# A change to a kernel

A Trainium2 kernel in Tile. Each change is traced through the code before it is run; then its result is given, and at the end why.

## The inputs

From the reference program:

~~~python
D_MODEL = 1024
BATCH = 1
SEQ = 256
DEPTH = 2
HEAD_DIM = 64
EPS = 1e-6
N_BRANCH = 3
CONV_WIDTH = D_MODEL
CONV_KERNEL = 31
RET_HEADS = 4
RET_QK_DIM = D_MODEL // RET_HEADS
RET_V_DIM = 2 * RET_QK_DIM
RET_CHUNK = 128
RET_THETA = 10000.0
ATTN_HEADS = D_MODEL // HEAD_DIM
ATTN_KV_HEADS = 4
ATTN_WINDOW = 128
ATTN_BLOCK = 128
ROPE_THETA = 500000.0
ROPE_DIM = HEAD_DIM // 4
IN_SPLITS = (
    2 * CONV_WIDTH,
    CONV_WIDTH,
    RET_HEADS * RET_QK_DIM,
    RET_HEADS * RET_QK_DIM,
    RET_HEADS * RET_V_DIM,
    RET_HEADS * RET_V_DIM,
    ATTN_HEADS * HEAD_DIM,
    ATTN_KV_HEADS * HEAD_DIM,
    ATTN_KV_HEADS * HEAD_DIM,
    ATTN_HEADS * HEAD_DIM,
    N_BRANCH * D_MODEL,
)
IN_WIDTH = sum(IN_SPLITS)
D_MIX = D_MODEL
N_Q_HEADS = 8
N_KV_HEADS = 2
GQA_GROUP = N_Q_HEADS // N_KV_HEADS
D_ATTN = N_Q_HEADS * HEAD_DIM
D_KV = N_KV_HEADS * HEAD_DIM
WINDOW = 128
ATT_BLOCK = 128
N_BUCKETS = 32
MAX_DISTANCE = 128
D_CONV = D_MIX // 4
CONV_WIDTH_2 = 3
def setup_inputs(seed=0):
    out = dict(first_inputs(seed))
    for name, value in second_inputs(seed + 1).items():
        if name != "x":
            out[name + "_2"] = value
    return out
def setup_inputs(seed=0):
    import zlib
    import numpy as np
    out = dict(_drawn_inputs(seed))
    spreads = {}
    factors = {'conv_b': 4.766,
     'conv_ln_g': 7.603,
     'conv_ln_b': 8.0,
     'q_norm_g': 8.0,
     'k_norm_g': 8.0,
     'attn_sink': 8.0,
     'norm1_g_2': 6.029,
     'norm2_g_2': 8.0,
     'q_norm_g_2': 8.0,
     'k_norm_g_2': 8.0,
     'attn_sink_2': 22.073,
     'sgu_b_2': 8.0,
     'out_norm_g_2': 6.944}
    for name, (base, spread) in spreads.items():
        noise = np.random.default_rng([zlib.crc32(name.encode()), seed]).standard_normal(out[name].shape)
        drawn = base * np.exp(spread * noise) if base else spread * noise
        out[name] = __import__('jax').numpy.asarray(drawn.astype(out[name].dtype))
    for name, factor in factors.items():
        out[name] = (out[name] * factor).astype(out[name].dtype)
    return out
~~~

## The kernel

This version passes the check below. Parts that the changes do not touch are left out, as marked.

~~~python
import math
from contextlib import ExitStack, nullcontext
import concourse.bass as bass
import concourse.tile as tile
from concourse import mybir
from concourse._compat import with_exitstack
F32 = mybir.dt.float32
F32R = mybir.dt.float32r
BF16 = mybir.dt.bfloat16
U32 = mybir.dt.uint32
I32 = mybir.dt.int32
AF = mybir.ActivationFunctionType
ALU = mybir.AluOpType
AX = mybir.AxisListType
PSUM = bass.MemoryType.PSUM
DRAM = bass.MemoryType.DRAM
P = 128
T = 256
D = 1024
KT = 8
DEPTH = 2
EPS = 1e-6
NEG = -1e30
RET_H = 4
LEAD = 420
MIX_ORDER = "0s12c3"
ORDER = False
PEER_NS, PEER_NI, ACT_T, AHEAD = 40, 12, 0, 2
UNORM = 2
HOLD, MARK = 2, 7
RAW_BUFS, HI_BUFS, LO_BUFS = 2, 3, 2
CONV_FIRST, CONV_STEP, TAPS, ADA_FIRST = 14, 4, 5, 38
W_IN_SLABS = (["ak", "av"] + [f"{n}{i}" for n in ("aq", "ag", "rq", "rk") for i in range(4)]
              + [f"{n}{i}" for n in ("cv", "rv", "rg") for i in range(8)]
              + [f"{n}{i}" for n in ("cg", "g0_", "g1_", "g2_") for i in range(4)])
@with_exitstack
def two_blocks_kernel(ctx: ExitStack, tc: tile.TileContext, ins: dict, out: bass.AP, stages=None):
    nc = tc.nc
    stages = stages or (("h", 0), ("h", 1), ("m", 0), ("p", 0), ("m", 1), ("p", 1))
    glob = ctx.enter_context(tc.tile_pool(name="glob", bufs=1))
    wpool = ctx.enter_context(tc.tile_pool(name="wpool", bufs=2))
    def const(name, shape, dt=F32, src=None, pool=glob):
        t = pool.tile(shape, dt, tag=name, name=name, bufs=1)
        nc.sync.dma_start(t, ins[name] if src is None else src)
        return t
    ident = const("ident", [P, P])
    ones_d = glob.tile([P, P], F32, tag="ones_d", name="ones_d")
    nc.vector.memset(ones_d, 1.0 / D)
    eps_c = glob.tile([P, 1], F32, tag="eps_c", name="eps_c")
    nc.vector.memset(eps_c, EPS)
    xT = glob.tile([P, KT, T], F32, tag="xT", name="xT")
    with tc.high_priority(offset=4 * LEAD):
        for k2 in range(KT // 2):
            nc.sync.dma_start(xT[:, 2 * k2:2 * k2 + 2, :], ins["xT"][:, 2 * k2:2 * k2 + 2, :])
    upool = ctx.enter_context(tc.tile_pool(name="upool", bufs=1))
    rinv = glob.tile([P, T], F32, tag="rinv", name="rinv")
    h_hi = glob.tile([P, KT, T], F32R, tag="h_hi", name="h_hi")
    h_lo = glob.tile([P, KT, T], F32R, tag="h_lo", name="h_lo")
    uid = [0]
    def nm(base):
        uid[0] += 1
        return f"{base}_{uid[0]}"
    def split(hi, lo, src):
        return nc.scalar.copy(hi, src), nc.vector.tensor_tensor(lo, src, hi.bitcast(F32), op=ALU.subtract)
    after = [None, None, 0, 0]
    def slab(src):
        with tc.high_priority(offset=LEAD):
            raw = wpool.tile([P, KT, 256], F32, tag="raw", name=nm("raw"), bufs=RAW_BUFS)
            nc.sync.dma_start(raw, src)
            hi = wpool.tile([P, KT, 256], F32R, tag="hi", name=nm("hi"), bufs=HI_BUFS)
            lo = wpool.tile([P, KT, 256], F32R, tag="lo", name=nm("lo"), bufs=LO_BUFS)
            with ExitStack() as es:
                after[2] += 1
                if after[0] is not None and HOLD < after[2] < HOLD + 5:
                    es.enter_context(tc.issue_after(after[0]))
                    es.enter_context(tc.issue_after(after[1]))
                nc.scalar.copy(hi, raw)
                nc.vector.tensor_tensor(lo, raw, hi.bitcast(F32), op=ALU.subtract)
        return hi, lo
    def mm_T(ps, w, act, k0=0, k1=KT):
        wh, wl = w
        ah, al = act
        for ct in range(2):
            c = slice(ct * P, (ct + 1) * P)
            for kt in range(k0, k1):
                s, e = kt == k0, kt == k1 - 1
                nc.tensor.matmul(ps[:, ct, :], wh[:, kt, c], ah[:, kt, :], start=s, stop=False)
                nc.tensor.matmul(ps[:, ct, :], wh[:, kt, c], al[:, kt, :], start=False, stop=False)
                m = nc.tensor.matmul(ps[:, ct, :], wl[:, kt, c], ah[:, kt, :], start=False, stop=e)
        return m
    def mm_R(ps, w, act):
        wh, wl = w
        ah, al = act
        for tt in range(2):
            c = slice(tt * P, (tt + 1) * P)
            for kt in range(KT):
                nc.tensor.matmul(ps[:, tt, :], ah[:, kt, c], wh[:, kt, :], start=kt == 0, stop=False)
                nc.tensor.matmul(ps[:, tt, :], ah[:, kt, c], wl[:, kt, :], start=False, stop=False)
                nc.tensor.matmul(ps[:, tt, :], al[:, kt, c], wh[:, kt, :], start=False, stop=kt == KT - 1)
    def u_tiles(dt=F32R):
        return [upool.tile([P, KT, T], dt, tag=t, name=nm(t)) for t in ("uh", "ul")]
    def rsqrt_wide(tmp, v, scale, r=None):
        t = tmp()
        r = tmp() if r is None else r
        nc.scalar.activation(t, v, AF.Sqrt, bias=eps_c, scale=scale)
        nc.vector.reciprocal(r, t)
        nc.vector.tensor_scalar(t, v, -0.5 * scale, -0.5 * EPS, op0=ALU.mult, op1=ALU.add)
        nc.vector.tensor_tensor(t, t, r, op=ALU.mult)
        nc.vector.tensor_tensor(t, t, r, op=ALU.mult)
        nc.vector.scalar_tensor_tensor(r, t, 1.5, r, op0=ALU.add, op1=ALU.mult)
        return r
    def rsqrt_small(pool, v, n, scale=1.0):
        ve, y, t = [pool.tile([P, 8], F32, tag=f"rs{i}", name=nm(f"rs{i}"))[:, :n] for i in range(3)]
        nc.vector.tensor_scalar(ve, v, scale, EPS, op0=ALU.mult, op1=ALU.add)
        nc.vector.tensor_scalar(y.bitcast(I32), ve.bitcast(I32), 1, None, op0=ALU.logical_shift_right)
        nc.vector.tensor_scalar(y.bitcast(I32), y.bitcast(I32), -1.0, float(0x5F3759DF), op0=ALU.mult, op1=ALU.add)
        for _ in range(3):
            nc.vector.scalar_tensor_tensor(t, ve, -0.5, y, op0=ALU.mult, op1=ALU.mult)
            nc.vector.tensor_tensor(t, t, y, op=ALU.mult)
            nc.vector.scalar_tensor_tensor(y, t, 1.5, y, op0=ALU.add, op1=ALU.mult)
        return y
    class Norm:
        def __init__(self, stage, ps, tmp, rt):
            self.ps, self.tmp, self.rt = ps, tmp, rt
            self.g, self.shift = gain(*stage)
            self.u = u_tiles()
        def acc(self, k2):
            with tc.high_priority(offset=LEAD + 100):
                self._acc(k2)
        def end(self):
            with tc.high_priority(offset=LEAD + 100):
                self._end()
            return self.u
        def _acc(self, k2):
            sq = self.tmp()
            nc.scalar.activation(sq, xT[:, 2 * k2:2 * k2 + 2, :], AF.Square)
            for k in range(2):
                nc.tensor.matmul(self.ps, ones_d, sq[:, k, :], start=(k2 == 0 and k == 0),
                                 stop=(k2 == KT // 2 - 1 and k == 1))
            for kt in (2 * k2, 2 * k2 + 1):
                g = self.g[:, kt:kt + 1]
                hi = self.u[0][:, kt, :]
                nc.scalar.activation(hi, xT[:, kt, :], AF.Copy, scale=g)
                nc.vector.scalar_tensor_tensor(self.u[1][:, kt, :], xT[:, kt, :], g, hi.bitcast(F32),
                                               op0=ALU.mult, op1=ALU.subtract)
        def _end(self):
            g, shift = self.g, self.shift
            r = rsqrt_wide(self.rt, self.ps, 1.0, rinv)
            for k2 in range(KT // 2):
                h = self.tmp()
                for k in range(2):
                    kt = 2 * k2 + k
                    nc.vector.scalar_tensor_tensor(h[:, k, :], xT[:, kt, :], g[:, kt:kt + 1], r,
                                                   op0=ALU.mult, op1=ALU.mult)
                    if shift is None:
                        a, d = split(h_hi[:, kt, :], h_lo[:, kt, :], h[:, k, :])
                    else:
                        sh = shift[:, kt:kt + 1]
                        a = nc.scalar.activation(h_hi[:, kt, :], h[:, k, :], AF.Identity, bias=sh)
                        d = nc.vector.scalar_tensor_tensor(h_lo[:, kt, :], h[:, k, :], sh, h_hi[:, kt, :].bitcast(F32),
                                                           op0=ALU.add, op1=ALU.subtract)
                    if kt == MARK:
                        after[:3] = [a.ins, d.ins, 0]
    def shift_bias(ps, pool, w, sh2):
        for ct in range(2):
            for kt in range(KT):
                for i in range(2):
                    nc.tensor.matmul(ps[:, ct, 0:2], w[i][:, kt, ct * P:(ct + 1) * P], sh2[:, kt, :],
                                     start=kt == 0 and i == 0, stop=kt == KT - 1 and i == 1)
        b = pool.tile([P, 2], F32, tag="sb", name=nm("sb"))
        nc.vector.tensor_reduce(b, ps[:, :, 0:2], axis=AX.X, op=ALU.add)
        return b
    rbc = rinv[:, None, :].to_broadcast([P, 2, T])
    def head_norm_R(pool, p, n, tag, nb, sqtag, sqb):
        qn = pool.tile([P, n, 64], F32, tag=tag, name=nm("qn"), bufs=nb)
        nc.scalar.copy(qn, p)
        sq = pool.tile([P, n, 64], F32, tag=sqtag, name=nm("hsq"), bufs=sqb)
        nc.scalar.activation(sq, qn, AF.Square)
        ss = pool.tile([P, 8], F32, tag="hss", name=nm("hss"))
        nc.vector.tensor_reduce(ss[:, :n], sq, axis=AX.X, op=ALU.add)
        r = rsqrt_small(pool, ss[:, :n], n, 1.0 / 64)
        nc.vector.tensor_tensor(qn, qn, r[:, :, None].to_broadcast([P, n, 64]), op=ALU.mult)
        return qn
    drp = ctx.enter_context(tc.tile_pool(name="drp", bufs=1, space=DRAM))
    h_layers = [l for k, l in stages if k == "h"]
    stages_m = [l for k, l in stages if k == "m"]
    if stages_m:
        tb_dram = [drp.tile([P, 383], F32, tag=f"tb{h}", name=f"tb{h}") for h in range(8)]
        g_dram = [drp.tile([13, P, T, 8], F32, tag=f"gd{i}", name=f"gd{i}") for i in range(DEPTH)]
    mods = {}
    if stages_m:
        for l in stages_m:
            mods[l] = glob.tile([P, 48], F32, tag=f"mod{l}", name=f"mod{l}")
            nc.sync.dma_start(mods[l], ins["b_ada"][l])
    gains = {}
    for k, l in stages:
        src = {"h": "norm_g", "m": "norm1_g", "p": "norm2_g"}[k]
        gains[k, l] = glob.tile([P, KT], F32, tag=f"gain{k}{l}", name=f"gain{k}{l}")
# ... lines 199 to 202 left out
    def gain(k, l):
        g = gains[k, l]
        if k == "h":
            return g, None
        while ada[l]:
            ada[l].pop(0)()
        o = 0 if k == "m" else 24
        nc.vector.scalar_tensor_tensor(g, mods[l][:, o + 8:o + 16], 1.0, g, op0=ALU.add, op1=ALU.mult)
        sh = mods[l][:, o:o + 8]
        sh2 = shifts[k, l] = glob.tile([P, KT, 2], F32R, tag=f"sh{k}{l}", name=f"sh{k}{l}")
        split(sh2[:, :, 0], sh2[:, :, 1], sh)
        return g, sh
    def ada_units(l, pool, cact):
        for j in range(48):
            def unit(j=j):
                w = pool.tile([P, D], F32, tag="S", name=nm("ada"), bufs=2)
                nc.sync.dma_start(w, ins["w_ada"][l, j])
                t = pool.tile([P, 1], F32, tag="adt", name=nm("adt"))
                nc.vector.scalar_tensor_tensor(w, w, 1.0, cact, op0=ALU.mult, op1=ALU.mult, accum_out=t)
                nc.vector.tensor_tensor(mods[l][:, j:j + 1], mods[l][:, j:j + 1], t, op=ALU.add)
            yield unit
    def toeplitz(pool, psum):
        relb = pool.tile([P, 1024], F32, tag="S", name="relb", bufs=2)[:32].rearrange("p (h c) -> p h c", h=8)
        ow = pool.tile([P, 1024], F32, tag="S", name="ow", bufs=2)
# ... lines 227 to 230 left out
        for h in range(8):
            pb = psum.tile([P, 512], F32, tag="sc", name=nm("ptb"), bufs=2)
            nc.tensor.matmul(pb[:, :383], relb[:, h, :], oneh, start=True, stop=True)
            row = pool.tile([P, 512], F32, tag="X", name=nm("row"), bufs=3)
            nc.vector.scalar_tensor_tensor(row[:, :383], pb[:, :383], 8.0, outw, op0=ALU.mult, op1=ALU.add)
            nc.scalar.dma_start(tb_dram[h], row[:, :383])
    def first_block(layers, following):
        with ExitStack() as bx:
            cp = bx.enter_context(tc.tile_pool(name="b1c", bufs=1))
            wk = bx.enter_context(tc.tile_pool(name="b1w", bufs=2))
            ps = bx.enter_context(tc.tile_pool(name="b1ps", bufs=2, space=PSUM))
# ... lines 242 to 244 left out
            if stages_m:
                cact = wk.tile([P, D], F32, tag="c_rows", name=nm("c_rows"), bufs=1)
# ... lines 247 to 250 left out
            norm = Norm(stages[0], ps.tile([P, 2, T], F32, tag="tr", name=nm("st"), bufs=2)[:, 0, :],
                        lambda: wk.tile([P, 2, T], F32, tag="X", name=nm("nx"), bufs=3),
                        lambda: wk.tile([P, T], F32, tag="w256", name=nm("rt"), bufs=2))
# ... lines 254 to 264 left out
    def hybrid(l, wk, psp, cst, uu, follow, toep, ada):
        def cc(name, shape):
            t = wk.tile(shape, F32, tag=name, name=nm(name), bufs=1)
            nc.sync.dma_start(t, ins[name][l])
            return t
        b_gate = cc("b_gate", [P, 24])
# ... lines 271 to 280 left out
        BUFS = {"A": 3, "Q": 4, "S": 2, "V": 1, "B": 2, "O": 3, "G": 2, "H": 2, "W": 1, "X": 3, "Y": 2}
        def tl(tag, shape=(P, 2, T)):
            return wk.tile(list(shape), F32, tag=tag, name=nm(tag), bufs=BUFS[tag])
        def bank(tag="mm"):
            return psp.tile([P, 2, T], F32, tag=tag, name=nm(tag), bufs={"mm": 3, "sc": 2, "tr": 2, "o": 1}[tag])
        lgam = wk.tile([P, 8], F32, tag="lgam", name=nm("lgam"), bufs=1)
# ... lines 287 to 289 left out
        for i, g in enumerate((qgr, kgr)):
            pair = []
            for n in ("rope_c", "rope_s"):
                t = wk.tile([P, 2, 16], F32, tag=f"{n}{i}", name=nm("rp"), bufs=1)
# ... lines 294 to 298 left out
        conv = wk.tile([P, KT, T], F32, tag="conv", name=nm("conv"), bufs=1)
        taps = []
        convs = list(range(KT))
        seen = [CONV_FIRST]
        def after_slab():
            for _ in range(2):
                if ada and nslab[0] > ADA_FIRST:
                    ada.pop(0)()
            for _ in range(TAPS):
                if taps:
                    taps.pop(0)()
            nslab[0] += 1
            if convs and nslab[0] >= seen[0]:
                seen[0] += CONV_STEP
                conv_unit(convs.pop(0))
        def z(name, orient="T", act=None):
            w = slab(ins["w_in"][l, W_IN_SLABS.index(name)])
            p = bank()
            (mm_T if orient == "T" else mm_R)(p, w, act or hh)
            return p
        def conv_unit(c, act=None):
# ... lines 320 to 324 left out
            sg = wk.tile([P, T], F32, tag="sg", name=nm("sg"))
            nc.scalar.activation(sg, p[:, 1, :], AF.Sigmoid)
            v = wk.tile([P, T + 30], F32, tag="cv", name=nm("cv"), bufs=2)
# ... lines 328 to 331 left out
            def tap(k):
                if k == 0:
                    nc.vector.tensor_scalar(a, v[:, :T], dw[:, c, 0:1], cb[:, c:c + 1], op0=ALU.mult, op1=ALU.add)
                else:
                    nc.vector.scalar_tensor_tensor(a, v[:, k:k + T], dw[:, c, k:k + 1], a, op0=ALU.mult, op1=ALU.add)
            taps.extend([lambda k=k: tap(k) for k in range(31)])
        def conv_norm():
# ... lines 339 to 354 left out
            r = rsqrt_wide(lambda: wk.tile([P, T], F32, tag="w256", name=nm("rt")), pv[:, 0, :], 1.0)
# ... lines 356 to 363 left out
        def operand():
            ops[0] += 1
            return [wk.tile([P, KT, T], F32R, tag=t, name=nm(t), bufs=1) for t in ("op_hi", "op_lo")] if ops[0] % 2 \
                else u_tiles()
        def silu_gate(name, tag="H"):
            p = z(name)
            g = tl(tag)
            nc.scalar.activation(g, p, AF.Silu)
            after_slab()
            return g
        merged = []
        def project(name, ops, b, first):
            for s in range(4):
                pg = z(f"g{b}_{s}")
                sg = tl("Y")
                for k in range(2):
                    col = b * 8 + 2 * s + k
                    nc.scalar.activation(sg[:, k, :], pg[:, k, :], AF.Sigmoid, bias=b_gate[:, col:col + 1])
                after_slab()
                p = bank()
                if len(ops) == 1:
                    mm_T(p, slab(ins[name][l, s]), ops[0])
                else:
                    for ct in range(2):
                        w = slab(ins[name][l, 2 * s + ct])
                        wh, wl = [x.rearrange("p k (h c) -> p (k h) c", h=2) for x in w]
                        for kt in range(2 * KT):
                            ah, al = [x[:, kt % KT, :] for x in ops[kt // KT]]
                            e = kt == 2 * KT - 1
                            nc.tensor.matmul(p[:, ct, :], wh[:, kt, :], ah, start=kt == 0, stop=False)
                            nc.tensor.matmul(p[:, ct, :], wh[:, kt, :], al, start=False, stop=False)
                            nc.tensor.matmul(p[:, ct, :], wl[:, kt, :], ah, start=False, stop=e)
                after_slab()
                if first:
                    merged.append(tl("Q"))
                m = merged[s]
                if first:
                    nc.vector.tensor_tensor(m, p, sg, op=ALU.mult)
                else:
                    nc.vector.tensor_tensor(sg, p, sg, op=ALU.mult)
                    nc.gpsimd.tensor_tensor(m, m, sg, op=ALU.add)
        def qk_R(name, rope, gcol, dst):
            p = z(name, "R")
            qn = head_norm_R(wk, p.rearrange("p a (h d) -> p (a h) d", h=4), 8, "Q", BUFS["Q"], "W", BUFS["W"])
            v = qn.rearrange("p (a h) d -> p a h d", a=2)
            c = wk.tile([P, 2, 4, 16], F32, tag="rc", name=nm("rc"))
            s = wk.tile([P, 2, 4, 16], F32, tag="rsn", name=nm("rsn"))
            nc.vector.tensor_tensor(c, v[:, :, :, 0:16], rope[0][:, :, None, :].to_broadcast([P, 2, 4, 16]), op=ALU.mult)
            nc.vector.tensor_tensor(s, v[:, :, :, 0:16], rope[1][:, :, None, :].to_broadcast([P, 2, 4, 16]), op=ALU.mult)
            nc.vector.tensor_tensor(v[:, :, :, 0:8], c[:, :, :, 0:8], s[:, :, :, 8:16], op=ALU.subtract)
            nc.vector.tensor_tensor(v[:, :, :, 8:16], c[:, :, :, 8:16], s[:, :, :, 0:8], op=ALU.add)
            pt = bank("tr")
            for k in range(2):
                for tt in range(2):
                    nc.tensor.transpose(pt[:, k, tt * P:(tt + 1) * P],
                                        qn[:, tt * 4 + 2 * k:tt * 4 + 2 * k + 2, :].rearrange("p a d -> p (a d)"), ident)
            nc.scalar.activation(dst, pt, AF.Copy, scale=gcol[:, 0:1])
            after_slab()
            return dst
        def attn_pair(s, k, qT, kT, va, gate):
            m = 2 * s + k
            kk = m // 4
            sc = tl("S", (P, 4, T))
            mx = wk.tile([P, 2, 2], F32, tag="mx", name=nm("mx"), bufs=3)
            for par in range(2):
                off = 64 * par
                pb = bank("sc")
                for it in range(2):
                    nc.tensor.matmul(pb[:, it, :], qT[off:off + 64, k, it * P:(it + 1) * P],
                                     kT[off:off + 64, kk, :], start=True, stop=True)
                for it in range(2):
                    nc.vector.tensor_tensor_reduce(sc[:, 2 * par + it, :], pb[:, it, :], cst["mask1"][:, it, :], 0.125,
                                                   sink[:, m, par:par + 1], ALU.add, ALU.max,
                                                   mx[:, par, it:it + 1])
            nc.vector.tensor_scalar(mx, mx, -1.0, None, op0=ALU.mult)
            es = wk.tile([P, 2, 2], F32, tag="es", name=nm("es"), bufs=3)
            nc.vector.tensor_tensor(es, mx, sink[:, m, :, None].to_broadcast([P, 2, 2]), op=ALU.add)
            sm = wk.tile([P, 2, 2], F32, tag="sm", name=nm("sm"), bufs=3)
            for par in range(2):
                for it in range(2):
                    q = 2 * par + it
                    nc.scalar.activation(sc[:, q, :], sc[:, q, :], AF.Exp, bias=mx[:, par, it:it + 1],
                                         accum_out=sm[:, par, it:it + 1])
            nc.scalar.activation(es, es, AF.Exp)
            nc.vector.tensor_tensor(sm, sm, es, op=ALU.add)
            nc.vector.reciprocal(sm, sm)
            po = bank("o")
            for par in range(2):
                off = 64 * par
                kv = 2 * kk + par
                for it in range(2):
                    q = 2 * par + it
                    nc.vector.tensor_scalar(sc[:, q, :], sc[:, q, :], sm[:, par, it:it + 1], None, op0=ALU.mult)
                pt = bank("tr")
                for jt in range(2):
                    for it in range(2):
                        nc.tensor.transpose(pt[:, jt, it * P:(it + 1) * P],
                                            sc[:, 2 * par + it, jt * P:(jt + 1) * P], ident)
                pT = tl("B")
                nc.scalar.copy(pT, pt)
                for jt in range(2):
                    nc.tensor.matmul(po[off:off + 64, 0, :], va[:, jt, kv * 64:(kv + 1) * 64], pT[:, jt, :],
                                     start=jt == 0, stop=jt == 1)
            nc.vector.tensor_tensor(gate[:, k, :], po[:, 0, :], gate[:, k, :], op=ALU.mult)
        for c in range(UNORM):
            conv_unit(convs.pop(0), uu)
            after_slab()
        kT = qk_R("ak", ropes[1], kgc, wk.tile([P, 2, T], F32, tag="kT", name=nm("kT"), bufs=1))
        pvv = z("av", "R")
        va = wk.tile([P, 2, T], F32, tag="va", name=nm("va"), bufs=1)
        nc.scalar.copy(va, pvv)
        after_slab()
        aop = operand()
        def attn_s(s):
            qT = qk_R(f"aq{s}", ropes[0], qgc, tl("Q"))
            gate = silu_gate(f"ag{s}", "G")
            for k in range(2):
                attn_pair(s, k, qT, kT, va, gate)
            split(aop[0][:, 2 * s:2 * s + 2, :], aop[1][:, 2 * s:2 * s + 2, :], gate)
        rops = [None, None]
        def ret_head(h):
            if h % 2 == 0:
                rops[h // 2] = operand()
            rot = []
            for s in range(2):
                p = z(("rq", "rk")[s] + str(h))
                tc_ = tl("X")
                ts_ = tl("X")
                nc.vector.tensor_tensor(tc_, p, cst["cos_r"][:, None, :].to_broadcast([P, 2, T]), op=ALU.mult)
                nc.vector.tensor_tensor(ts_, p, cst["sin_r"][:, None, :].to_broadcast([P, 2, T]), op=ALU.mult)
                o = tl("A")
                nc.gpsimd.tensor_tensor(o[:, 0, :], tc_[:, 0, :], ts_[:, 1, :], op=ALU.subtract)
                nc.gpsimd.tensor_tensor(o[:, 1, :], tc_[:, 1, :], ts_[:, 0, :], op=ALU.add)
                rot.append(o)
                after_slab()
            v = tl("V", (P, 2, 512))
            for s in range(2):
                p = z(f"rv{2 * h + s}", "R")
                nc.scalar.copy(v[:, :, s * T:(s + 1) * T], p)
                after_slab()
            dec = tl("X")
            db = tl("X")
            nc.scalar.activation(dec, cst["dist_f"], AF.Exp, scale=lgam[:, h:h + 1])
            nc.scalar.activation(db, cst["dist_b"], AF.Exp, scale=lgam[:, 4 + h:5 + h])
            nc.gpsimd.tensor_tensor(dec, dec, db, op=ALU.mult)
            sT = tl("O")
            pb = bank("sc")
            for jt in range(2):
                for k in range(2):
                    nc.tensor.matmul(pb[:, jt, :], rot[1][:, k, jt * P:(jt + 1) * P], rot[0][:, k, :],
                                     start=k == 0, stop=k == 1)
            nc.vector.scalar_tensor_tensor(sT, pb, 1.0 / 16, dec, op0=ALU.mult, op1=ALU.mult)
            gates = [silu_gate(f"rg{2 * h + i}") for i in range(2)]
            o_sb = []
            for it in range(2):
                po = bank("sc").rearrange("p a b -> p (a b)")
                for jt in range(2):
                    nc.tensor.matmul(po, sT[:, jt, it * P:(it + 1) * P], v[:, jt, :], start=jt == 0, stop=jt == 1)
                st = wk.tile([P, 6], F32, tag="bst", name=nm("bst"))
                nc.vector.bn_stats(st, po)
                mv = wk.tile([P, 2], F32, tag="bmv", name=nm("bmv"))
                nc.vector.bn_aggr(mv, st)
                r = rsqrt_small(wk, mv[:, 1:2], 1)
                nb = wk.tile([P, 1], F32, tag="nb", name=nm("nb"))
                nc.vector.scalar_tensor_tensor(nb, mv[:, 0:1], -1.0, r, op0=ALU.mult, op1=ALU.mult)
                o = tl("O", (P, 512))
                nc.scalar.activation(o, po, AF.Identity, bias=nb[:, 0:1], scale=r[:, 0:1])
                o_sb.append(o)
            op = rops[h // 2]
            for d2 in range(2):
                pt = bank("tr")
                for k in range(2):
                    for it in range(2):
                        dt_ = 2 * d2 + k
                        nc.tensor.transpose(pt[:, k, it * P:(it + 1) * P], o_sb[it][:, dt_ * P:(dt_ + 1) * P], ident)
                nc.vector.tensor_tensor(gates[d2], pt, gates[d2], op=ALU.mult)
                c0 = 4 * (h % 2) + 2 * d2
                split(op[0][:, c0:c0 + 2, :], op[1][:, c0:c0 + 2, :], gates[d2])
        attn_s(0)
        ret_head(0)
        attn_s(1)
        attn_s(2)
        ret_head(1)
        attn_s(3)
        project("w_attn_out", [aop], 2, True)
        ret_head(2)
        ret_head(3)
        conv_norm()
        project("w_ret_out", rops, 1, False)
        if toep:
            toeplitz(wk, psp)
        cop = operand()
        for s in range(4):
            g = silu_gate(f"cg{s}")
            nc.vector.tensor_tensor(g, g, conv[:, 2 * s:2 * s + 2, :], op=ALU.mult)
            split(cop[0][:, 2 * s:2 * s + 2, :], cop[1][:, 2 * s:2 * s + 2, :], g)
        project("w_conv_out", [cop], 0, False)
        mop = operand()
        for s in range(4):
            split(mop[0][:, 2 * s:2 * s + 2, :], mop[1][:, 2 * s:2 * s + 2, :], merged[s])
        norm = follow and Norm(follow, bank("tr")[:, 0, :], lambda: tl("X"),
                               lambda: wk.tile([P, T], F32, tag="w256", name=nm("rt")))
        for s in range(4):
            p = bank()
            mm_T(p, slab(ins["w_out"][l, s]), mop)
            xs = xT[:, 2 * s:2 * s + 2, :]
            nc.vector.tensor_tensor(xs, xs, p, op=ALU.add)
            if norm:
                norm.acc(s)
        return norm and norm.end()
    def mix(l, uu, follow):
        with ExitStack() as bx:
            wk = bx.enter_context(tc.tile_pool(name=f"mx{l}", bufs=2))
            psp = bx.enter_context(tc.tile_pool(name=f"mxp{l}", bufs=2, space=PSUM))
            mod = mods[l]
            def cc(name, shape, src=None):
                t = wk.tile(shape, F32, tag=name, name=nm(name), bufs=1)
                nc.scalar.dma_start(t, ins[name][l] if src is None else src)
                return t
            BUFS = {"A": 3, "S": 4, "B": 4, "X": 4, "Y": 6}
            def tl(tag, shape=(P, 2, T)):
                return wk.tile(list(shape), F32, tag=tag, name=nm(tag), bufs=BUFS[tag])
            def bank(tag="mm"):
                return psp.tile([P, 2, T], F32, tag=tag, name=nm(tag), bufs={"mm": 3, "sc": 2, "tr": 2, "o": 1}[tag])
            qg = cc("q_norm_g2", [P, 1])
            kg = cc("k_norm_g2", [P, 1])
            sink = cc("attn_sink2", [P, 8])
            convw = cc("conv_w", [P, 2, 3])
            sguw = cc("sgu_w", [P, 4, P])
            sgub = cc("sgu_b", [P, 2, P])
            ong = cc("out_norm_g", [P, KT])
            causal = cc("causal", [P, P], src=ins["causal"])
            toep = wk.tile([P, 8, T], F32, tag="toep", name=nm("toep"), bufs=1)
            for h in range(8):
                src = tb_dram[h]
                nc.scalar.dma_start(toep[:, h, :], bass.AP(tensor=src.tensor, offset=src.offset + 127,
                                                         ap=[[382, P], [1, T]]))
            hh = (h_hi, h_lo)
            nslab = [0]
            def z(i, orient="T"):
                w = slab(ins["w_in2"][l, i])
                p = bank()
                (mm_T if orient == "T" else mm_R)(p, w, hh)
                return p
            def zu(i):
                w = slab(ins["w_in2"][l, i])
                b = shift_bias(bank("sc"), wk, w, shifts["m", l])
                p = bank()
                mm_T(p, w, uu)
                t = tl("Y")
                nc.vector.tensor_tensor(t, p, rbc, op=ALU.mult)
                return t, b
            def conv_in():
                ccs, b = zu(5)
                for c in range(2):
                    nc.scalar.activation(ccs[:, c, :], ccs[:, c, :], AF.Identity, bias=b[:, c:c + 1])
                ch, b = zu(6)
                zp = wk.tile([P, 2, T + 2], F32, tag="zp", name=nm("zp"), bufs=1)
                nc.vector.memset(zp[:, :, 0:2], 0.0)
                for c in range(2):
                    nc.vector.scalar_tensor_tensor(zp[:, c, 2:], ch[:, c, :], b[:, c:c + 1], ccs[:, c, :],
                                                   op0=ALU.add, op1=ALU.mult)
                return zp
            zp = conv_in()
            pkv = z(0, "R")
            va = wk.tile([P, 2, P], F32, tag="va", name=nm("va"), bufs=1)
            nc.scalar.copy(va, pkv[:, :, P:])
            ks = wk.tile([P, 2, P], F32, tag="ks", name=nm("ks"), bufs=1)
            nc.scalar.copy(ks, pkv[:, :, :P])
            kn = head_norm_R(wk, ks.rearrange("p a (h d) -> p (a h) d", h=2), 4, "A", 3, "X", 4)
            kT = wk.tile([P, T], F32, tag="kT", name=nm("kT"), bufs=1)
            pt = bank("tr")
            for tt in range(2):
                nc.tensor.transpose(pt[:, 0, tt * P:(tt + 1) * P],
                                    kn[:, 2 * tt:2 * tt + 2, :].rearrange("p a d -> p (a d)"), ident)
            nc.scalar.activation(kT, pt[:, 0, :], AF.Copy, scale=kg[:, 0:1])
            qTs = []
            for s in range(2):
                p = z(1 + s, "R")
                qn = head_norm_R(wk, p.rearrange("p a (h d) -> p (a h) d", h=4), 8, "A", 3, "X", 4)
                pt = bank("tr")
                for k in range(2):
                    for tt in range(2):
                        nc.tensor.transpose(pt[:, k, tt * P:(tt + 1) * P],
                                            qn[:, tt * 4 + 2 * k:tt * 4 + 2 * k + 2, :].rearrange("p a d -> p (a d)"),
                                            ident)
                qT = wk.tile([P, 2, T], F32, tag="qT", name=nm("qT"))
                nc.scalar.activation(qT, pt, AF.Copy, scale=qg[:, 0:1])
                qTs.append(qT)
            ysq = wk.tile([P, 4, T], F32, tag="ysq", name=nm("ysq"), bufs=1)
            mop = (wk.tile([P, KT, T], F32R, tag="op_hi", name=nm("op_hi"), bufs=1),
                   wk.tile([P, KT, T], F32R, tag="op_lo", name=nm("op_lo"), bufs=1))
            def attn_head(m, par, po):
                off = 64 * par
                hd = 4 * par + m
                sk = sink[:, hd:hd + 1]
                pb = bank("sc")
                q = qTs[m // 2][off:off + 64, m % 2, :]
                k = kT[off:off + 64, :]
                nc.tensor.matmul(pb[:, 0, :P], q[:, 0:P], k[:, 0:P], start=True, stop=True)
                nc.tensor.matmul(pb[:, 1, :], q[:, P:], k, start=True, stop=True)
                s = tl("S")
                mx = wk.tile([P, 2], F32, tag="mx", name=nm("mx"), bufs=4)
                nc.vector.tensor_tensor_reduce(s[:, 0, :P], pb[:, 0, :P], toep[:, hd, P:], 0.125, sk,
                                               ALU.add, ALU.max, mx[:, 0:1])
                nc.vector.tensor_tensor_reduce(s[:, 1, :], pb[:, 1, :], toep[:, hd, :], 0.125, sk,
                                               ALU.add, ALU.max, mx[:, 1:2])
                nc.vector.tensor_scalar(mx, mx, -1.0, None, op0=ALU.mult)
                es = wk.tile([P, 2], F32, tag="es", name=nm("es"), bufs=4)
                nc.vector.tensor_scalar(es, mx, sk, None, op0=ALU.add)
                sm = wk.tile([P, 2], F32, tag="sm", name=nm("sm"), bufs=4)
                nc.scalar.activation(s[:, 0, :P], s[:, 0, :P], AF.Exp, bias=mx[:, 0:1], accum_out=sm[:, 0:1])
                nc.scalar.activation(s[:, 1, :], s[:, 1, :], AF.Exp, bias=mx[:, 1:2], accum_out=sm[:, 1:2])
                nc.scalar.activation(es, es, AF.Exp)
                nc.vector.tensor_tensor(sm, sm, es, op=ALU.add)
                nc.vector.reciprocal(sm, sm)
                nc.vector.tensor_scalar(s[:, 0, :P], s[:, 0, :P], sm[:, 0:1], None, op0=ALU.mult)
                nc.vector.tensor_scalar(s[:, 1, :], s[:, 1, :], sm[:, 1:2], None, op0=ALU.mult)
                pt = bank("tr")
                nc.tensor.transpose(pt[:, 0, :P], s[:, 0, :P], ident)
                nc.tensor.transpose(pt[:, 0, P:], s[:, 1, :P], ident)
                nc.tensor.transpose(pt[:, 1, P:], s[:, 1, P:], ident)
                pT = tl("B")
                nc.scalar.copy(pT[:, 0, :], pt[:, 0, :])
                nc.scalar.copy(pT[:, 1, P:], pt[:, 1, P:])
                vh = slice(par * 64, (par + 1) * 64)
                nc.tensor.matmul(po[off:off + 64, 0, :], va[:, 0, vh], pT[:, 0, :], start=True, stop=False)
                nc.tensor.matmul(po[off:off + 64, 0, P:], va[:, 1, vh], pT[:, 1, P:], start=False, stop=True)
            def head(m):
                po = bank("o")
                for par in range(2):
                    attn_head(m, par, po)
                g = ong[:, m:m + 1]
                nc.scalar.activation(ysq[:, m, :], po[:, 0, :], AF.Square)
                nc.scalar.activation(mop[0][:, m, :], po[:, 0, :], AF.Copy, scale=g)
                nc.vector.scalar_tensor_tensor(mop[1][:, m, :], po[:, 0, :], g, mop[0][:, m, :].bitcast(F32),
                                               op0=ALU.mult, op1=ALU.subtract)
            def out_norm(src, k0, n):
# ... lines 702 to 708 left out
                r = rsqrt_wide(lambda: wk.tile([P, T], F32, tag="w256", name=nm("rt")), pst[:, 0, :], 8.0 / n)
# ... lines 710 to 717 left out
            def sgu():
                psv = z(3, "R")
                sv = psv.rearrange("p a (g c) -> p (a g) c", g=4)
                mu = wk.tile([P, 8], F32, tag="smu", name=nm("mu"), bufs=4)
                nc.vector.tensor_reduce(mu, sv, axis=AX.X, op=ALU.add)
                nc.vector.tensor_scalar(mu, mu, 1.0 / 64, None, op0=ALU.mult)
                vn = wk.tile([P, 8, 64], F32, tag="vn", name=nm("vn"), bufs=1)
# ... lines 725 to 727 left out
                var = wk.tile([P, 8], F32, tag="smu", name=nm("var"), bufs=4)
# ... lines 729 to 745 left out
            def conv():
                pcb = z(7)
                yc = tl("Y")
                for c in range(2):
                    nc.vector.tensor_scalar(yc[:, c, :], zp[:, c, 0:T], convw[:, c, 0:1], None, op0=ALU.mult)
                    for j in range(1, 3):
                        nc.vector.scalar_tensor_tensor(yc[:, c, :], zp[:, c, j:j + T], convw[:, c, j:j + 1],
                                                       yc[:, c, :], op0=ALU.mult, op1=ALU.add)
                nc.vector.tensor_tensor(yc, yc, pcb, op=ALU.mult)
                out_norm(yc, 4, 2)
# ... lines 756 to 765 left out
            ra = rsqrt_wide(lambda: wk.tile([P, T], F32, tag="ra", name=nm("ra")), pst[:, 0, :], 2.0)
            norm = follow and Norm(follow, bank("tr")[:, 0, :], lambda: tl("X"),
                                   lambda: wk.tile([P, T], F32, tag="w256", name=nm("rt")))
# ... lines 769 to 784 left out
    def peer(l, uu, follow):
        NS, NI = PEER_NS, PEER_NI
        GS = 2 * NI
        NGR = (P - GS) // 8
        with ExitStack() as bx:
            wk = bx.enter_context(tc.tile_pool(name=f"pr{l}", bufs=2))
            psp = bx.enter_context(tc.tile_pool(name=f"prp{l}", bufs=2, space=PSUM))
            mod = mods[l]
            def bank(tag="mm"):
                return psp.tile([P, 2, T], F32, tag=tag, name=nm(tag), bufs=2)
            iotaf = wk.tile([P, P], F32, tag="iotaf", name=nm("iotaf"), bufs=1)
            nc.scalar.dma_start(iotaf, ins["iota"])
            hh = (h_hi, h_lo)
            ab = wk.tile([P, 2, T], BF16, tag="ab", name=nm("ab"), bufs=1)
            w3 = wk.tile([P, 3, T], BF16, tag="w3", name=nm("w3"), bufs=1)
            w3f = wk.tile([P, T], F32, tag="w3f", name=nm("w3f"), bufs=1)
            acti = wk.tile([P, GS, T], F32, tag="acti", name=nm("acti"), bufs=1)
            actl = wk.tile([P, 2 * (NS - NI - 8), T], F32, tag="actl", name=nm("actl"), bufs=1)
            last = [None]
            def in_order():
                return tc.issue_after(last[0].ins) if ORDER and last[0] is not None else nullcontext()
            def down(b2, dst):
                w = slab(ins["down"][l, b2])
                ps = bank()
                with in_order():
                    last[0] = mm_T(ps, w, hh)
                nc.scalar.activation(dst, ps, AF.Gelu)
            with ExitStack() as tx:
                tk = tx.enter_context(tc.tile_pool(name=f"tk{l}", bufs=2))
                tops = tk.tile([P, 2, 16, 16], F32, tag="tops", name=nm("tops"), bufs=1)
                topi = tk.tile([P, 2, 16, 16], U32, tag="topi", name=nm("topi"), bufs=1)
                topf = tk.tile([P, 2, 16, 16], F32, tag="topf", name=nm("topf"), bufs=1)
                bs = tk.tile([P, 2, 8, 16], F32, tag="bs", name=nm("bs"), bufs=1)
                bp = tk.tile([P, 2, 8, 16], U32, tag="bp", name=nm("bp"), bufs=1)
                def top16(vals, idx, src, work):
                    nc.vector.max(vals[:, 0:8], src)
                    nc.vector.max_index(idx[:, 0:8], vals[:, 0:8], src)
                    nc.vector.match_replace(work, vals[:, 0:8], src, -3.0e38)
                    nc.vector.max(vals[:, 8:16], work)
                    nc.vector.max_index(idx[:, 8:16], vals[:, 8:16], work)
                with tc.tile_pool(name=f"tt{l}", bufs=2) as tq:
                    for h in range(8):
                        w = slab(ins["w_pq"][l, h])
                        qT = tq.tile([P, 2, T], F32, tag="qT", name=nm("qT"))
                        if h < UNORM:
                            pb = psp.tile([P, 2, T], F32, tag="acc0", name=nm("pb"), bufs=1)
# ... lines 831 to 839 left out
                        sk = tq.tile([P, 2, P], F32, tag="sk", name=nm("sk"))
                        nc.scalar.dma_start(sk, ins["subk"][l, h])
                        pss = psp.tile([P, 4, P], F32, tag="g", name=nm("pss"))
# ... lines 843 to 846 left out
                        s = tq.tile([P, 4, P], F32, tag="s", name=nm("s"))
                        nc.scalar.copy(s, pss)
                        for p in range(2):
                            for tt in range(2):
                                wkk = tq.tile([P, P], F32, tag="mr", name=nm("mr"))
                                top16(tops[:, tt, 2 * h + p, :], topi[:, tt, 2 * h + p, :], s[:, p * 2 + tt, :], wkk)
                        cd = tq.tile([P, 2, 64], F32, tag="cd", name=nm("cd"))
# ... lines 854 to 859 left out
                        for tt in range(2):
                            cm = tq.tile([P, 64], F32, tag="cm", name=nm("cm"))
                            top16(bs[:, tt, h, :], bp[:, tt, h, :], cd[:, tt, :], cm)
                spare = u_tiles(F32)
                def saved(i):
                    t = spare[i // 4] if i < 8 else actl
                    k = 2 * (i % 4) if i < 8 else 2 * (i - 8)
                    return t[:, k:k + 2, :]
                for i in range(NI):
                    down(i, acti[:, 2 * i:2 * i + 2, :])
                dk = tx.enter_context(tc.tile_pool(name=f"dk{l}", bufs=2))
                nc.vector.tensor_copy(topf, topi)
                ti = [dk.tile([P, 2, P], I32, tag=f"ti{i}", name=nm("ti"), bufs=1) for i in range(2)]
                tf = [dk.tile([P, 2, P], F32, tag=f"tf{i}", name=nm("tf"), bufs=1) for i in range(3)]
                selb = dk.tile([P, 2, 2, P], BF16, tag="selb", name=nm("selb"), bufs=1)
# ... lines 875 to 887 left out
                jj = dk.tile([P, 16, P], BF16, tag="jj", name=nm("jj"), bufs=1)
                nc.scalar.copy(jj, iotaf[:, 0:16, None].to_broadcast([P, 16, P]))
                for tt in range(2):
                    res = dk.tile([P, 3, P], F32, tag="res", name=nm("res"))
                    for q in range(2):
                        tx_ = dk.tile([P, 16, 8, 16], BF16, tag="tx", name=nm("tx"))
                        nc.scalar.copy(tx_, topf[:, tt].rearrange("p (h q) j -> p q j h", q=2)[:, q, :, :, None]
                                       .to_broadcast([P, 16, 8, 16]))
                        eq = dk.tile([P, 16, P], BF16, tag="eq", name=nm("eq"))
# ... lines 897 to 901 left out
                    ex = dk.tile([P, 8, 16], F32, tag="ex", name=nm("ex"))
# ... lines 903 to 905 left out
                    se = dk.tile([P, 8], F32, tag="se", name=nm("se"))
# ... lines 907 to 910 left out
                    pt = psp.tile([P, 4, P], F32, tag="g", name=nm("ptr"))
# ... lines 912 to 915 left out
                    wr = dk.tile([P, P], F32, tag="wr", name=nm("wr"))
# ... lines 917 to 921 left out
            wu = bx.enter_context(tc.tile_pool(name=f"up{l}", bufs=2))
            NT = 8
            iota = wu.tile([P, P, NT], BF16, tag="iota", name=nm("iota"), bufs=1)
            nc.vector.tensor_copy(iota, iotaf[:, :, None].to_broadcast([P, P, NT]))
            stg = None
            for t8 in range(T // NT):
                tsl = slice(t8 * NT, (t8 + 1) * NT)
                oh = [wu.tile([P, P, NT], BF16, tag=g, name=nm("oh"), bufs=b)
# ... lines 930 to 941 left out
                if t8 % 2 == 0:
                    stg = wu.tile([P, NGR * 128], F32, tag="gt", name=nm("stg"), bufs=2).rearrange(
                        "p (g t b) -> p g t b", g=NGR, t=16)
                for q in range(NT // 4):
                    pg = psp.tile([P, 4, P], F32, tag="g", name=nm("pg"))
# ... lines 947 to 960 left out
            accs = [psp.tile([P, 512], F32, tag=f"acc{i}", name=nm("acc"), bufs=1) for i in range(4)]
            gtile = None
            wa_q = {}
            def late(b2):
# ... lines 965 to 967 left out
                else:
                    wa = wu.tile([P, 2, T], F32, tag="ua", name=nm("wa"), bufs=4)
                    down(b2, wa)
                if (2 * b2 - GS) % 8 == 0:
                    gtile = wu.tile([P, T, 8], F32, tag="gt", name=nm("gt"), bufs=2)
# ... lines 973 to 976 left out
            for b2 in range(64):
# ... lines 978 to 986 left out
                wah = wu.tile([P, 2, T], F32R, tag="ub", name=nm("wah"), bufs=2)
                wal = wu.tile([P, 2, T], F32R, tag="uc", name=nm("wal"), bufs=2)
# ... lines 989 to 1000 left out
            yR = wu.tile([P, 2, D], F32, tag="gt", name=nm("yR"), bufs=2)
# ... lines 1002 to 1004 left out
            norm = follow and Norm(follow, bank()[:, 0, :], lambda: wu.tile([P, 2, T], F32, tag="ua", name=nm("nx"), bufs=4),
                                   lambda: wu.tile([P, T], F32, tag="ud", name=nm("rt"), bufs=2))
            for c in range(KT):
                pt = psp.tile([P, 512], F32, tag="g", name=nm("pty"))
# ... lines 1009 to 1023 left out
def _layout(inputs):
    import numpy as np
    f = np.float32
    A = {k: np.asarray(v) for k, v in inputs.items()}
    o = {}
    def slabs(w):
        L, K, N = w.shape
        w = w.reshape(L, 8, 128, N // 256, 256)
        return np.ascontiguousarray(w.transpose(0, 3, 2, 1, 4))
    def cols(v):
        v = v.reshape(v.shape[:-1] + (-1, 128))
        return np.ascontiguousarray(np.swapaxes(v, -1, -2))
    def bc(v):
        return np.ascontiguousarray(np.broadcast_to(v[:, None], (v.shape[0], 128) + v.shape[1:]))
# ... lines 1038 to 1040 left out
    def angles(theta, half):
        inv = np.power(f(theta), -np.arange(half, dtype=f) / f(half)).astype(f)
        return (inv[:, None] * pos[None, :]).astype(f)
# ... lines 1044 to 1051 left out
    def jt(m):
        return np.ascontiguousarray(m.reshape(2, 128, 256).transpose(1, 0, 2).astype(f))
# ... lines 1054 to 1061 left out
    def s256(v, k):
        return v[k * 256:(k + 1) * 256]
# ... lines 1064 to 1082 left out
    for n in "qk":
        g = A[f"{n}_norm_g"]
        o[f"{n}g_row"] = bc(g[:, :16])
        o[f"{n}g_col"] = np.tile(np.concatenate([np.ones((2, 16), f), g[:, 16:]], 1), (1, 2))[:, :, None]
# ... lines 1087 to 1099 left out
    o["q_norm_g2"] = np.tile(A["q_norm_g_2"], (1, 2))[:, :, None]
    o["k_norm_g2"] = np.tile(A["k_norm_g_2"], (1, 2))[:, :, None]
# ... lines 1102 to 1130 left out
def kernel(**inputs):
# ... lines 1132 to 1136 left out
    for name, a in _layout(inputs).items():
        a = np.ascontiguousarray(a)
        arrays[f"in_{name}_dram"] = a
        args[name] = nc.dram_tensor(f"in_{name}_dram", a.shape, mybir.dt.from_np(a.dtype), kind="ExternalInput").ap()
    out = nc.dram_tensor("out_0_dram", (P, KT, T), F32, kind="ExternalOutput").ap()
# ... lines 1142 to 1147 left out
~~~

## The check

Each version is built for the chip and then run in the instruction-level simulator with its race detector on. The run must end, and the outputs must be finite and agree with the reference within bounds. A version can fail by a data race, a semaphore race, a deadlock, NaN or inf, wrong values, a read of memory that it has not written, or a refusal by the build. The simulator fills memory that was never written with NaN and refuses most reads of bytes that still belong to an earlier tile. Tile gives a tile its slot at its first write; tiles of one tag take their slots in the order in which the code first writes them, while other ready work may be reordered; a deadlock over slots is found when the kernel is built. The race detector takes semaphore waits and drains, with what follows from them, as order. Queue order serves between TensorE's matmuls and transposes, except in the row-tile case below; on another engine it does not order a compute instruction's write after an earlier compute instruction's read, whatever the distance. It also counts as data races, when nothing orders them, two engines on one PSUM bank and 32-partition quadrant, reads included; two matmuls from different row tiles of one tiling mode into one bank and quadrant; and two Pool instructions in which different Q7 cores both read or both write the same 16 partitions, the cores being counted from each operand's start partition. A wait on an engine's compute instruction covers its earlier compute instructions. Most reads of SBUF or PSUM bytes last written under another tensor's name are refused, padding included.

## Change 1, to the kernel above

~~~diff
--- before.py
+++ after.py
@@ -542,9 +542,10 @@
         attn_s(0)
         ret_head(0)
         attn_s(1)
+        ret_head(1)
         attn_s(2)
-        ret_head(1)
         attn_s(3)
+        ret_head(2)
         project("w_attn_out", [aop], 2, True)
         ret_head(2)
         ret_head(3)
~~~

### Trace

1. The single hunk has three edits in `hybrid`'s call list.
   - `ret_head(1)` is added before `attn_s(2)`, and the old `ret_head(1)` after `attn_s(2)` is removed.
   - `ret_head(2)` is added after `attn_s(3)` and before `project("w_attn_out", [aop], 2, True)`. The old `ret_head(2)` after `project` stays, so head 2 is traced twice.
   - Touched: tags A, X, V, O, H, the "sc"/"tr"/"mm" banks, slab tags raw/hi/lo, the counter `ops`, and the operand tags op_hi/op_lo and uh/ul.

2. `ret_head(1)` moved. Does it take a new operand? `if h % 2 == 0: rops[h // 2] = operand()` skips h = 1, and `op = rops[0]` is the tile from head 0. It writes columns c0 = 4 and 6, each two wide, so 4..7. `attn_s(2)` writes `aop` columns 4..5, a different tile. The retention tags A, X, V, O, H are not held by `attn_s`, whose long-lived tiles are `kT`, `va`, `aop`. The slabs and banks taken by either call are released inside that call. This move closes.

3. Operand sequence. `operand()` does `ops[0] += 1` and alternates between `op_hi`/`op_lo` with `bufs=1` and `u_tiles()`, whose pool `upool` has `bufs=1`. The start value of `ops` is in left-out lines; with 0 the calls run as follows.
   - Before: `aop` = 1 (op), head 0 = 2 (u), head 2 = 3 (op), `cop` = 4 (u), `mop` = 5 (op).
   - After: `aop` = 1 (op), head 0 = 2 (u), first head 2 = 3 (op), second head 2 = 4 (u), `cop` = 5 (op), `mop` = 6 (u).
   With the other start parity, the two names swap and the same spacing remains.

4. First `ret_head(2)`. Can it write its operand? Its `split(op[0][:, 0:2, :], ...)` is the first write of a new op_hi, while the only slot belongs to `aop`. The reads of `aop` are in `project("w_attn_out", ...)`, later in the code. That project needs slabs, "mm" banks, Q and Y. The stalled tail of head 2 holds H, which none of the project's own lines need. Ready work may be reordered, so the project could run ahead and free `aop`. This alone is not certain to lock.

5. Second `ret_head(2)`. `rops[1]` is rebound to operand 4, a fresh uh/ul pair. Its slot belongs to `rops[0]`, operand 2, written by heads 0 and 1. When is `rops[0]` last read? In `project("w_ret_out", rops, 1, False)`, for every s from 0 to 3 and both ct: `ah, al = [x[:, kt % KT, :] for x in ops[kt // KT]]`, where kt 0..7 read `rops[0]` and kt 8..15 read `rops[1]`.

6. Could that project finish all its `rops[0]` reads before `rops[1]` is written, as step 4's project could?
   - s = 0, ct = 0: the slab takes one hi and one lo slot; kt 0..7 can run; kt 8..15 need operand 4, which has no slot yet.
   - The slab's `wl` is read at kt 15, so its lo slot stays held.
   - s = 0, ct = 1: a second slab takes the second lo slot, held likewise. `LO_BUFS` is 2.
   - s = 1: `z("g1_1")` needs a third lo tile. Tiles of one tag are first written in code order, and no lo slot can come free.
   - Hence the `rops[0]` reads of s = 1, 2 and 3 are never reached, even if TensorE work were reordered as freely as possible.

7. The cycle: the first write of operand 4's uh waits for the release of `rops[0]`. That release waits for the matmuls of s = 1..3. Those wait for a lo slot. The lo slots wait for kt 8..15 of s = 0, which read operand 4. `ret_head(3)` writes operand 4 too, so it cannot help. No order of ready work breaks this. In the old code operand 3 used the other tag pair, so both halves of `rops` lived side by side.

8. Remaining places. Extra `after_slab()` calls only drain `taps`, `convs` and `ada` earlier. The first head 2's op tile is written in columns 0..3 and never read by a matmul. `cop` and `mop` swap tags, after the lock. No new operand shape appears, and no SBUF size grows, since every tag is reused.

9. Weighing: step 4 is a possible stall and step 7 a certain one, found when slots are assigned at build. No race or value fault can be met before it, because the build finds the cycle. Left-out lines could change only the parity, which step 3 shows to be harmless to the finding. The forecast is a slot deadlock.

Verdict before the run: it deadlocks (chance of passing: 3 in 100).

### Result

The version deadlocked.

~~~text
DeadlockException: Deadlock detected!
Tile b_gate_843_6735 (needed by I-6736, InstDMACopy from kernel.py::268) is waiting for a slot of tag 'b_gate' of pool 'b1w' (bufs=1); all of that tag's slots are held by b_gate_14_202.
Tile conv_ln_g_846_6741 (needed by I-6742, InstDMACopy from kernel.py::268) is waiting for a slot of tag 'conv_ln_g' of pool 'b1w' (bufs=1); all of that tag's slots are held by conv_ln_g_17_208.
Tile conv_ln_b_847_6743 (needed by I-6744, InstDMACopy from kernel.py::268) is waiting for a slot of tag 'conv_ln_b' of pool 'b1w' (bufs=1); all of that tag's slots are held by conv_ln_b_18_210.
Tile uh_475_3788 (needed by I-4291, InstTensorCopy from kernel.py::64) is waiting for a slot of tag 'uh' of pool 'upool' (bufs=1); all of that tag's slots are held by uh_107_784.
Tile H_599_4665 (needed by I-4666, InstActivation from kernel.py::371) is waiting for a slot of tag 'H' of pool 'b1w' (bufs=2); all of that tag's slots are held by H_520_4144, H_529_4216.
Tile cv_1017_7986 (needed by I-7987, InstMemset from kernel.py::328) is waiting for a slot of tag 'cv' of pool 'b1w' (bufs=2); all of that tag's slots are held by cv_866_6828, cv_873_6896.
Tile lo_661_5070 (needed by I-5072, InstTensorTensor from kernel.py::78) is waiting for a slot of tag 'lo' of pool 'wpool' (bufs=2); all of that tag's slots are held by lo_651_4950, lo_654_5004.
Tile raw_672_5190 (needed by I-5191, InstDMACopy from kernel.py::69) is waiting for a slot of tag 'raw' of pool 'wpool' (bufs=2); all of that tag's slots are held by raw_659_5067, raw_669_5136.
Tile mm_662_5073 (needed by I-5074, InstMatmult from kernel.py::87) is waiting for a slot of tag 'mm' of pool 'b1ps' (bufs=3); all of that tag's slots are held by mm_598_4616, mm_607_4688, mm_648_4946.
Tile tr_631_4828 (needed by I-4829, InstMatmult from kernel.py::345) is waiting for a slot of tag 'tr' of pool 'b1ps' (bufs=2); all of that tag's slots are held by tr_629_4806, tr_630_4814.
[cut]
~~~

## Trying a fix

Step 7 found this cycle: `uh_475` is the second head 2's operand, `uh_107` is `rops[0]`, and `lo_651`, `lo_654` are the s = 0 slabs of `w_ret_out`, blocking `lo_661`. The printed message is cut. The repair tried here calls `ret_head(2)` once; the added early call stays.

~~~diff
--- before.py
+++ after.py
@@ -548,5 +548,4 @@
         ret_head(2)
         project("w_attn_out", [aop], 2, True)
-        ret_head(2)
         ret_head(3)
         conv_norm()
~~~

With one call, `rops[1]` takes the op pair beside `rops[0]` in the u pair, and `cop` and `mop` regain their old tags. The remaining risk is step 4: head 2's splits wait for `aop`, read in the later project. `H_520` and `H_529` belong to the second head 2, so the first head 2's gates were already released and that wait resolved. The `after_slab()` total also returns to its old value. A pass is likely. Chance of passing: 94 in 100.

The patched version passed the check.

The pass confirms that calling `ret_head(2)` once removes the cycle and that the wait of head 2's splits for `aop` resolves; the patched version was not run on a chip. The patch cures the fault, adds no order, and keeps both early calls, giving up only the repeated head. Dropping the added call instead would also part the operands, but would give up head 2's early place; that was not run.

## Why change 1 failed

The rule is Tile's slot rule, as the check states it: a tile takes its slot at its first write, and tiles of one tag are first written in code order. On a single-slot tag the later tile therefore waits for the last use of the earlier one. A loop that reads two operands together needs both to hold slots at once, unless it can finish its reads of the older one first. Before the change one call of `operand()` per pair of heads put the two halves of `rops` on different tag pairs.

On a chip. The build stops while the instructions are being ordered, so no program exists and nothing reaches a chip.

The trace in hindsight. Steps 5 to 7 hold and decided it: the rebinding of `rops[1]` onto the pair of `rops[0]`, then the two lo slots taken in s = 0 and the third refused in s = 1.

The result settles two doubts. The start parity left open in step 3 is the assumed one, since head 0 holds uh. The stall of step 4 did not lock in the failing version, and the pass shows that it does not in the patched version either.

Step 8 passed over `mop` moving to uh/ul, the pair that `Norm` also takes through `u_tiles()`; whether that would lock as well was not run. The patched version does not have it.

To carry over. When a call that allocates from an alternating pair of single-slot tags is added or repeated, number the allocations again and check that operands read together in one loop still sit on different tags. If they do not, see whether that loop can finish its reads of the older operand with the slots it has.
